# Zero-filling of the expert-output rows in DRAM: its extent, its source buffer, its place in the schedule and the waits around it

A Trainium2 kernel in raw Bass, reviewed for correctness before it was run.

## The reference

~~~python
import jax, jax.numpy as jnp
from jax import lax
import numpy as np
D_MODEL = 1024
BATCH = 1
SEQ = 512
DEPTH = 1
GRID_W = 64
D_CONV = 512
CONV_K = 31
NA_HEADS = 8
NA_HEAD_DIM = 64
D_NA = NA_HEADS * NA_HEAD_DIM
D_IN = 2 * D_CONV + 3 * D_NA
D_MIX = D_CONV + D_NA
WIN_H = 8
WIN_W = 16
QB = WIN_W
KBW = 2 * WIN_W
N_COL_BLOCKS = GRID_W // QB
N_EXPERTS = 32
TOP_K = 4
D_FF = D_MODEL
SWIGLU_LIMIT = 7.0
SWIGLU_ALPHA = 1.702
MOE_BLOCK = 128
EPS = 1e-5
kernel_name = "hybrid_conformer_conv_natten2d_moe_encoder"
def rmsnorm(x, g):
    xf = x.astype(jnp.float32)
    y = xf * lax.rsqrt(jnp.mean(xf * xf, axis=-1, keepdims=True) + EPS) * g.astype(jnp.float32)
    return y.astype(x.dtype)
def conformer_conv(a, g, conv_w, conv_b, ln_g, ln_b):
    u = a * jax.nn.sigmoid(g)
    u = lax.conv_general_dilated(
        u, conv_w[:, None, :].astype(u.dtype), window_strides=(1,),
        padding=[(CONV_K // 2, CONV_K // 2)],
        dimension_numbers=("NWC", "WIO", "NWC"),
        feature_group_count=D_CONV) + conv_b
    uf = u.astype(jnp.float32)
    mu = jnp.mean(uf, axis=-1, keepdims=True)
    var = jnp.mean(jnp.square(uf - mu), axis=-1, keepdims=True)
    un = (uf - mu) * lax.rsqrt(var + EPS) * ln_g.astype(jnp.float32) + ln_b.astype(jnp.float32)
    return jax.nn.silu(un).astype(a.dtype)
def neighbourhood_attention(q, k, v, rpb):
    B, S, H, Dh = q.shape
    rows = S // GRID_W
    kh = min(WIN_H, rows)
    scale = Dh ** -0.5
    qg = q.reshape(B, rows, N_COL_BLOCKS, QB, H, Dh)
    kg = k.reshape(B, rows, GRID_W, H, Dh)
    vg = v.reshape(B, rows, GRID_W, H, Dh)
    col = jnp.arange(GRID_W, dtype=jnp.int32).reshape(N_COL_BLOCKS, QB)
    c0 = jnp.clip(col - WIN_W // 2, 0, GRID_W - WIN_W)
    blk_start = jnp.clip(jnp.arange(N_COL_BLOCKS, dtype=jnp.int32) * QB - WIN_W // 2, 0, GRID_W - KBW)
    key_col = blk_start[:, None] + jnp.arange(KBW, dtype=jnp.int32)[None, :]
    col_valid = (key_col[:, None, :] >= c0[:, :, None]) & (key_col[:, None, :] < c0[:, :, None] + WIN_W)
    dcol_idx = jnp.clip(key_col[:, None, :] - col[:, :, None], -(WIN_W - 1), WIN_W - 1) + (WIN_W - 1)
    valid = col_valid[None, :, None, :, None, :]
    def row_fn(args):
        i, q_row = args
        r0 = jnp.clip(i - kh // 2, 0, rows - kh)
        k_slab = lax.dynamic_slice_in_dim(kg, r0, kh, axis=1)
        v_slab = lax.dynamic_slice_in_dim(vg, r0, kh, axis=1)
        k_blk = k_slab[:, :, key_col]
        v_blk = v_slab[:, :, key_col]
        s = jnp.einsum("bnqhd,brnkhd->bnhqrk", q_row, k_blk,
                       preferred_element_type=jnp.float32) * scale
        drow_idx = r0 + jnp.arange(kh, dtype=jnp.int32) - i + (WIN_H - 1)
        bias = rpb[:, drow_idx[None, None, :, None], dcol_idx[:, :, None, :]]
        s = s + jnp.moveaxis(bias, 0, 1)[None].astype(jnp.float32)
        s = jnp.where(valid, s, jnp.float32(-1e30))
        p = jax.nn.softmax(s.reshape(B, N_COL_BLOCKS, H, QB, kh * KBW), axis=-1)
        p = p.reshape(B, N_COL_BLOCKS, H, QB, kh, KBW).astype(v.dtype)
        return jnp.einsum("bnhqrk,brnkhd->bnqhd", p, v_blk)
    out = lax.map(row_fn, (jnp.arange(rows, dtype=jnp.int32), jnp.moveaxis(qg, 1, 0)))
    return jnp.moveaxis(out, 0, 1).reshape(B, S, H * Dh)
def mixer(xn, w_in, b_in, conv_w, conv_b, ln_g, ln_b, rpb, w_out, b_out):
    B, S, _ = xn.shape
    proj = jnp.einsum("bsd,de->bse", xn, w_in) + b_in
    glu_a, glu_g, q, k, v = jnp.split(
        proj, [D_CONV, 2 * D_CONV, 2 * D_CONV + D_NA, 2 * D_CONV + 2 * D_NA], axis=-1)
    conv_out = conformer_conv(glu_a, glu_g, conv_w, conv_b, ln_g, ln_b)
    na_out = neighbourhood_attention(q.reshape(B, S, NA_HEADS, NA_HEAD_DIM),
                                     k.reshape(B, S, NA_HEADS, NA_HEAD_DIM),
                                     v.reshape(B, S, NA_HEADS, NA_HEAD_DIM), rpb)
    mixed = jnp.concatenate([conv_out, na_out], axis=-1)
    return jnp.einsum("bse,ed->bsd", mixed, w_out) + b_out
def moe(xn, w_router, b_router, w_gate, b_gate, w_up, b_up, w_down, b_down):
    B, S, D = xn.shape
    T = B * S
    xt = xn.reshape(T, D)
    logits = (xt @ w_router + b_router).astype(jnp.float32)
    top_vals, top_idx = lax.top_k(logits, TOP_K)
    gates = jax.nn.softmax(top_vals, axis=-1)
    tk = T * TOP_K
    exp_flat = top_idx.reshape(tk)
    tok_flat = jnp.arange(tk, dtype=jnp.int32) // TOP_K
    gate_flat = gates.reshape(tk)
    order = jnp.argsort(exp_flat)
    s_exp, s_tok, s_gate = exp_flat[order], tok_flat[order], gate_flat[order]
    sizes = jnp.bincount(exp_flat, length=N_EXPERTS).astype(jnp.int32)
    offsets = jnp.cumsum(sizes) - sizes
    padded = (sizes + MOE_BLOCK - 1) // MOE_BLOCK * MOE_BLOCK
    pad_ends = jnp.cumsum(padded)
    pad_offsets = pad_ends - padded
    dest = pad_offsets[s_exp] + jnp.arange(tk, dtype=jnp.int32) - offsets[s_exp]
    cap = tk + N_EXPERTS * MOE_BLOCK
    n_blocks = cap // MOE_BLOCK
    tok_pad = jnp.zeros((cap,), jnp.int32).at[dest].set(s_tok)
    gate_pad = jnp.zeros((cap,), jnp.float32).at[dest].set(s_gate)
    blk_exp = jnp.minimum(
        jnp.searchsorted(pad_ends, jnp.arange(n_blocks, dtype=jnp.int32) * MOE_BLOCK, side="right"),
        N_EXPERTS - 1).astype(jnp.int32)
    x_blocks = xt[tok_pad].reshape(n_blocks, MOE_BLOCK, D)
    def expert_block(args):
        xb, e = args
        gt = jnp.minimum(xb @ w_gate[e] + b_gate[e], SWIGLU_LIMIT)
        up = jnp.clip(xb @ w_up[e] + b_up[e], -SWIGLU_LIMIT, SWIGLU_LIMIT)
        hdn = (up + 1.0) * (gt * jax.nn.sigmoid(SWIGLU_ALPHA * gt))
        return hdn @ w_down[e] + b_down[e]
    y = lax.map(expert_block, (x_blocks, blk_exp)).reshape(cap, D)
    y = y * gate_pad[:, None].astype(y.dtype)
    out = jax.ops.segment_sum(y, tok_pad, num_segments=T)
    return out.reshape(B, S, D)
def setup_inputs(seed: int = 0) -> dict:
    key = jax.random.key(seed)
    ks = jax.random.split(key, 22)
    def nrm(k, shape, scale):
        return jax.random.normal(k, shape, jnp.float32) * scale
    return {
        "x": nrm(ks[0], (BATCH, SEQ, D_MODEL), 1.0),
        "g_mix": 1.0 + nrm(ks[1], (DEPTH, D_MODEL), 0.02),
        "w_in": nrm(ks[2], (DEPTH, D_MODEL, D_IN), D_MODEL ** -0.5),
        "b_in": nrm(ks[3], (DEPTH, D_IN), 0.01),
        "conv_w": nrm(ks[4], (DEPTH, CONV_K, D_CONV), CONV_K ** -0.5),
        "conv_b": nrm(ks[5], (DEPTH, D_CONV), 0.01),
        "ln_g": 1.0 + nrm(ks[6], (DEPTH, D_CONV), 0.02),
        "ln_b": nrm(ks[7], (DEPTH, D_CONV), 0.01),
        "rpb": nrm(ks[8], (DEPTH, NA_HEADS, 2 * WIN_H - 1, 2 * WIN_W - 1), 0.02),
        "w_out": nrm(ks[9], (DEPTH, D_MIX, D_MODEL), D_MIX ** -0.5),
        "b_out": nrm(ks[10], (DEPTH, D_MODEL), 0.01),
        "g_ffn": 1.0 + nrm(ks[11], (DEPTH, D_MODEL), 0.02),
        "w_router": nrm(ks[12], (DEPTH, D_MODEL, N_EXPERTS), D_MODEL ** -0.5),
        "b_router": nrm(ks[13], (DEPTH, N_EXPERTS), 0.01),
        "w_gate": nrm(ks[14], (DEPTH, N_EXPERTS, D_MODEL, D_FF), D_MODEL ** -0.5),
        "b_gate": nrm(ks[15], (DEPTH, N_EXPERTS, D_FF), 0.01),
        "w_up": nrm(ks[16], (DEPTH, N_EXPERTS, D_MODEL, D_FF), D_MODEL ** -0.5),
        "b_up": nrm(ks[17], (DEPTH, N_EXPERTS, D_FF), 0.01),
        "w_down": nrm(ks[18], (DEPTH, N_EXPERTS, D_FF, D_MODEL), D_FF ** -0.5),
        "b_down": nrm(ks[19], (DEPTH, N_EXPERTS, D_MODEL), 0.01),
        "g_final": 1.0 + nrm(ks[20], (D_MODEL,), 0.02),
    }
def reference(x, g_mix, w_in, b_in, conv_w, conv_b, ln_g, ln_b, rpb, w_out, b_out,
              g_ffn, w_router, b_router, w_gate, b_gate, w_up, b_up, w_down, b_down, g_final):
    h = x
    for l in range(DEPTH):
        xn = rmsnorm(h, g_mix[l])
        h = h + mixer(xn, w_in[l], b_in[l], conv_w[l], conv_b[l], ln_g[l], ln_b[l],
                      rpb[l], w_out[l], b_out[l])
        xn = rmsnorm(h, g_ffn[l])
        h = h + moe(xn, w_router[l], b_router[l], w_gate[l], b_gate[l], w_up[l], b_up[l],
                    w_down[l], b_down[l])
    return rmsnorm(h, g_final)
_drawn_inputs = setup_inputs
def setup_inputs(seed=0):
    import zlib
    import numpy as np
    out = dict(_drawn_inputs(seed))
    spreads = {}
    factors = {'ln_b': 4.794,
     'rpb': 4.608,
     'b_gate': 8.0,
     'b_up': 8.0,
     'b_down': 8.0,
     'g_final': 8.702,
     'b_in': 2.667}
    for name, (base, spread) in spreads.items():
        noise = np.random.default_rng([zlib.crc32(name.encode()), seed]).standard_normal(out[name].shape)
        drawn = base * np.exp(spread * noise) if base else spread * noise
        out[name] = __import__('jax').numpy.asarray(drawn.astype(out[name].dtype))
    for name, factor in factors.items():
        out[name] = (out[name] * factor).astype(out[name].dtype)
    return out
~~~

## The kernel before

This version passed the check below.

Parts that the change does not touch are left out, as marked.

~~~python
import numpy as np
import concourse.bass as bass
from concourse import mybir
from contextlib import ExitStack
F32 = mybir.dt.float32
F32R = mybir.dt.float32r
BF16 = mybir.dt.bfloat16
I32 = mybir.dt.int32
U32 = mybir.dt.uint32
ALU = mybir.AluOpType
ACT = mybir.ActivationFunctionType
AX = mybir.AxisListType
P = 128
SEQ, D_MODEL = 512, 1024
GRID_W, N_ROWS = 64, 8
QB = 16
NQ = GRID_W // QB
D_CONV, CONV_K = 512, 31
PAD = CONV_K // 2
HEADS, HEAD_DIM = 8, 64
WIN_H, WIN_W = 8, 16
N_EXPERTS, TOP_K, D_FF = 32, 4, 1024
EPS = 1e-5
SWIGLU_LIMIT, SWIGLU_ALPHA = 7.0, 1.702
NEG = 1e30
KD = D_MODEL // P
CC = D_CONV // P
HALF = D_MODEL // 2
RPB_H, RPB_W = 2 * WIN_H - 1, 2 * WIN_W - 1
RPB_PITCH = 64
RUN = WIN_H * RPB_PITCH
CAP = 128
SMALL = CAP // 2
NO_TOKEN = 2 * SEQ
EXTRA = (SEQ - 1) // CAP
MAX_OVERFLOW = (SEQ * TOP_K - 1) // CAP
N_BLOCKS = N_EXPERTS + MAX_OVERFLOW
LATE = N_EXPERTS - 2
COLS = N_BLOCKS + 2 - N_BLOCKS % 2
NJ = NQ * TOP_K
UNITS = 7
PIECES, PIECE = 12, 2048
KPP = PIECE // D_MODEL
HIGH_RING = 4
AHEAD = HIGH_RING - 1
GATE, UP, DOWN = 0, 4, 8
RAW = D_MODEL
SILU_TOP = float(SWIGLU_ALPHA * SWIGLU_LIMIT / (1.0 + np.exp(-SWIGLU_ALPHA * SWIGLU_LIMIT)))
TAIL = 8 + PIECES * (N_EXPERTS - 1)
EXTRA_BASE = PIECES * N_EXPERTS
def encoder_kernel(nc, x, g_mix, w_in, b_in, conv_w, conv_b, ln_g, ln_b, rpb, w_out, b_out,
# ... lines 52 to 54 left out
    with ctx:
        def sem(name):
            return ctx.enter_context(nc.semaphore(name))
        rpb_pad = nc.dram_tensor("rpb_pad", [QB, HEADS * RPB_H + 1, RPB_PITCH], F32, kind="Internal").ap()
        xn2_rows = nc.dram_tensor("xn2_rows", [SEQ, D_MODEL], F32, kind="Internal").ap()
        y_rows = nc.dram_tensor("y_rows", [N_BLOCKS * CAP, D_MODEL], F32, kind="Internal").ap()
        free = [-(-nc.sbuf_base // 64) * 64]
        def area(name, shape, dt=F32):
            at = free[0]
            size = int(np.prod(shape[1:])) * (2 if dt == BF16 else 4)
            free[0] = at + -(-size // 128) * 128 if name == "area_u" else at + -(-size // 32) * 32
            return nc.alloc_sbuf_tensor_at(name, shape, dt, offset=at), at
        def sb(name, shape, dt=F32):
            return area(name, shape, dt)[0]
        def over(name, at, word, shape, dt=F32R):
            return nc.alloc_sbuf_tensor_at(name, shape, dt, offset=at + 4 * word)
        h = sb("h", [P, NQ, D_MODEL])
        ring, ring_at = area("ring", [P, UNITS, KD * HALF])
        area_a, a_at = area("area_a", [P, 4096])
        area_q, q_at = area("area_q", [P, 2048])
        area_k, k_at = area("area_k", [P, 2048])
# ... lines 76 to 90 left out
        hT_low = over("hT_low", m_at, 3072, [P, 2, 4 * CAP])
        xS = over("xS", k_at, 0, [P, KD, 2, SMALL])
        hS = over("hS", m_at, 2048, [P, KD, 2, SMALL])
        bias_u = over("bias_u", t_at, 1024, [P, D_MODEL])
        fold_d = over("fold_d", m_at, 1024, [SMALL, D_MODEL])
        gate_rows = over("gate_rows", q_at, 512, [P, NQ, P])
        gate_cols = over("gate_cols", v_at, 128, [P, NQ, P])
# ... lines 98 to 114 left out
        k_high = over("k_high", ring_at, 2 * 4096, [P, 4, KD, P])
        v_high = over("v_high", ring_at, 3 * 4096, [P, KD, HALF])
        win_low = [over(f"win_low{i}", ring_at, i * 4096, [P, KD, HALF]) for i in range(1, 6)]
        wout_low = [over(f"wout_low{i}", ring_at, p * 4096, [P, KD, HALF]) for i, p in enumerate((6, 1))]
        wout_high = [over(f"wout_high{i}", ring_at, p * 4096, [P, KD, HALF]) for i, p in enumerate((2, 3))]
        conv_high = over("conv_high", m_at, 0, [P, CC, SEQ])
        conv_low = [over(f"conv_low{i}", u_at, 512 * i, [P, SEQ]) for i in range(CC)]
        attn_high = over("attn_high", ring_at, 4 * 4096, [P, 4, SEQ])
        attn_low = over("attn_low", ring_at, 2048, [P, 4, SEQ])
        groups = [(1 + i % 2, i // 2) for i in range(8)] + [(3, c) for c in range(4)] + [(4, c) for c in range(4)]
        def split_parts(g):
            if g >= 16:
                ks = slice(2 * (g - 16), 2 * (g - 16) + 2)
                return unit(5)[:, ks, :], v_high[:, ks, :], win_low[4][:, ks, :]
            place, c = groups[g]
            cols = slice(c * P, (c + 1) * P)
            high = glu_high[:, g % 4] if g < 8 else q0_high[:, :, :] if g == 8 else (q_high, k_high)[place - 3][:, c]
            return unit(place)[:, :, cols], high, win_low[place - 1][:, :, cols]
        qT = area_q[:, :].rearrange("p (k t) -> p k t", k=4)
        kT = area_k[:, :].rearrange("p (k t) -> p k t", k=4)
        v_sb = area_v[:, :].rearrange("p (n f) -> p n f", n=NQ)
        u_pad = area_u[:, :].rearrange("p (c t) -> p c t", c=CC)
        mixedT = area_m[:, 0:2048].rearrange("p (k t) -> p k t", k=CC)
        xn_tile = area_q[:, :].rearrange("p (b d) -> p b d", b=2)
        gmix_row = area_k[:, 0:1024]
        zeros = area_t[:, 2112:2112 + HALF]
        sg = area_v[:, 0:1024].rearrange("p (b t) -> p b t", b=2)
        stage = area_m[:, 0:1024].rearrange("p (s q) -> p s q", s=8)
        raw_bias = area_m[:, 2048:3072].rearrange("p (b t) -> p b t", b=2)
        mask = area_m[:, 3072:3072 + 768]
        sq = area_u[:, 0:2048].rearrange("p (b t) -> p b t", b=CC)
        ln_rs = area_a[:, 1024:1536]
        convT_out = [area_u[:, 512 * c:512 * (c + 1)] for c in range(CC)]
        T_mid = area_t[:, 0:2048].rearrange("p (h t) -> p h t", h=HEADS)
        v_mix = area_t[:, 2048:3072].rearrange("p (n f) -> p n f", n=2)
        T_edge = ring[:, 0, :].rearrange("p (e h t) -> p h e t", h=HEADS, e=2)
        S_sb = area_m[:, 2048:2816].rearrange("p (b t) -> p b t", b=3)
        P_sb = area_m[:, 2816:3584].rearrange("p (b t) -> p b t", b=3)
        PT_sb = area_a[:, 0:512].rearrange("p (b t) -> p b t", b=2)
        O_sb = area_a[:, 512:1024]
        wr = area_t[:, 2048:2304].rearrange("p (k e) -> p k e", k=KD)
        br_row = area_t[:, 2304:2336]
        xn2 = area_a[:, :].rearrange("p (n d) -> p n d", n=NQ)
        xn2T = [a[:, :].rearrange("p (b k t) -> p b k t", b=2, k=KD) for a in (area_q, area_k)]
        gffn_row = area_v[:, 0:1024]
        gfin_row = area_a[:, 0:1024]
        down_stage = area_a[:, 0:1024]
        xg = area_m[:, 0:1024]
        row_order = [(0, n) for n in range(NQ)] + [(r, n) for n in range(NQ) for r in range(1, TOP_K)]
        row_buf = [xg] + [w_raw[i // 2][:, (i % 2) * D_MODEL:(i % 2 + 1) * D_MODEL] for i in range(8)]
        ROW_BUFS, ROW_SEMS = len(row_buf), 6
# ... lines 166 to 239 left out
        pair = [ctx.enter_context(nc.psum_tensor(f"pair{i}", [P, 1024], F32)) for i in range(4)]
# ... lines 241 to 270 left out
        bq_ready = sem("bq_ready")
        proj_done = sem("proj_done")
        act_evac = sem("act_evac")
        glu_ready = sem("glu_ready")
# ... lines 275 to 319 left out
        slot_ready = sem("slot_ready")
        zeros_ready = sem("zeros_ready")
        overflow_ready = sem("overflow_ready")
        xg_loaded = sem("xg_loaded")
# ... lines 324 to 342 left out
        up_bias_moved = sem("up_bias_moved")
        halves_zeroed = sem("halves_zeroed")
        sorted_ready = sem("sorted_ready")
        sorted_turned = sem("sorted_turned")
# ... lines 347 to 357 left out
        y_ready = sem("y_ready")
        y_stored = sem("y_stored")
        extra_stored = sem("extra_stored")
        rank_step = sem("rank_step")
# ... lines 362 to 385 left out
        KEYS = 2 * P
        OUT_BANKS = ((0, 1), (2, 3), (4, 6), (5, 7))
        PT_BANKS = (4, 6)
        ROUTE_BANKS = (4, 6, 5, 7)
        WOUT_PARTS = ((1, 2), (1, 3), (0, 2), (0, 3), (1, 0), (1, 1), (0, 0), (0, 1))
        TAP_STEPS = 18
        CENTRE_AT, SQUARE_AT, TURN_AT = 19, 20, 23
        MEAN_OF, VAR_OF = {14: 0, 15: 1, 17: 2, 18: 3}, {29: 0, 30: 1, 31: 2, 32: 3}
        next_tap, last_tap = [0] * CC, [0] * CC
        steps = [(n, hd) for n in range(NQ) for hd in range(HEADS)]
        NS = len(steps)
# ... lines 397 to 404 left out
        def _(sp):
# ... lines 406 to 410 left out
            for n in range(NQ):
                sp.wait_ge(x_loaded[n], 16)
            for i, col in enumerate((1, 0, 2, 3, 4)):
                sp.dma_start(unit(1 + i), win_v[:, :, col * HALF:(col + 1) * HALF]).then_inc(win_loaded[i], 16)
            spare = y_rows[LATE * CAP:, :].rearrange("(p i) (j f) -> p (i j) f", p=CAP, f=HALF)
            sp.wait_ge(rpb_stored, 16 * QB)
            copy_size = (HEADS * RPB_H + 1) * RPB_PITCH
            for pair in range(HEADS // 2):
                if pair:
                    sp.wait_ge(tables_ready, 8 * pair)
                for r in range(N_ROWS):
                    start = (2 * pair * RPB_H + WIN_H - 1 - r) * RPB_PITCH + QB - 1
                    src = bass.AP(rpb_pad.tensor, rpb_pad.offset + start,
                                  [[copy_size - 1, QB], [RPB_H * RPB_PITCH, 2], [1, RUN]])
                    sp.dma_start(raw_bias[r::N_ROWS, :, :], src).then_inc(raw_loaded, 16)
                if pair == 0:
                    sp.wait_ge(zeros_ready, 1)
                    sp.dma_start(spare, zeros[0:CAP].unsqueeze(1).to_broadcast([CAP, spare.shape[1], spare.shape[2]])).then_inc(halves_zeroed, 16)
                    halves = y_rows[0:LATE * CAP, :].rearrange("(m s i) (j f) -> (i j) m s f", s=4, i=SMALL, f=HALF)[:, :, 2, :]
                    sp.dma_start(halves, zeros.unsqueeze(1).to_broadcast([P, LATE // 2, HALF])).then_inc(halves_zeroed, 16)
            def load(i, e):
                sp.dma_start(w_raw[i][:, :], piece_src(i, e)).then_inc(raw_piece[i], 16)
            sp.wait_ge(proj_done, 12)
            sp.dma_start(unit(1), wout_v[:, :, HALF:]).then_inc(wout_loaded[1], 16)
            sp.wait_ge(proj_done, 20)
            sp.dma_start(unit(6), wout_v[:, :, 0:HALF]).then_inc(wout_loaded[0], 16)
            for i in range(3):
                load(i, 0)
            sp.wait_ge(wout_done, 2 * NQ)
            for i in range(3, 7):
                load(i, 0)
            sp.wait_ge(xn2_stored, 16 * NQ)
            sp.wait_ge(xn2_transposed, 2 * NQ)
            sp.wait_ge(xg_loaded, 16)
            for i in (7, 8, 9, 11):
                load(i, 0)
            def reload(i, e, at):
                sp.wait_ge(piece_used, at + 1)
                load(i, e)
            def expert_at(b):
                return sp.value_load(order[0:1, bass.ds(b, 1)], min_val=0, max_val=N_EXPERTS - 1)
            sp.wait_ge(order_ready, 1)
            second = expert_at(1)
            for i in range(GATE, DOWN):
                if i == UP:
                    sp.wait_ge(gate_rows_ready, 1)
                    load(10, 0)
# ... lines 458 to 481 left out
        def _(pool):
# ... lines 483 to 493 left out
            g.affine_select(out=before, in_=before, compare_op=ALU.is_gt, fill=0.0,
                            base=0, pattern=[[1, P]], channel_multiplier=-1).then_inc(consts_ready, 1)
            g.memset(zeros, 0.0).then_inc(zeros_ready, 1)
            g.memset(rpb_tile[:, :], 0.0).then_inc(rpb_zeroed, 1)
            g.iota(iota_i[:, :], [[QB, 3], [1, QB], [0, N_ROWS]], base=0, channel_multiplier=0).then_inc(iotas_ready, 1)
# ... lines 499 to 510 left out
                           rpb[0].rearrange("h a b -> (h a) b")).then_inc(rpb_tile_loaded, 16)
            def rstd_of(i, ready):
                g.tensor_scalar(ms[:, i:i + 1], ss[:, i:i + 1], 1.0 / D_MODEL, EPS, ALU.mult, ALU.add).then_inc(ms_ready, 1)
                pool.wait_ge(ms_ready, i + 1)
                g.tensor_tensor(rstd[:, i:i + 1], ms[:, i:i + 1], minus_half[:, :], ALU.pow).then_inc(rstd_ready, 1)
            for n in range(NQ):
                pool.wait_ge(ss_ready, n + 1)
                rstd_of(n, ss_ready)
            pool.wait_ge(rpb_tile_loaded, 16)
            for c in range(QB):
                pool.dma_start(rpb_pad[c], rpb_tile[:, :]).then_inc(rpb_stored, 16)
            pool.wait_ge(zeros_ready, 1)
            pool.dma_start(y_rows[0:1, :].rearrange("o (j f) -> o j f", f=HALF),
                           zeros[0:1].unsqueeze(1).to_broadcast([1, 2, HALF])).then_inc(y_stored, 16)
            pool.wait_ge(xn_ready, NQ)
            pool.wait_ge(tables_ready, 4 * HEADS)
            for n in range(NQ):
                pool.dma_start(h[:, n, :], row_bcast(b_out, D_MODEL), accum_op=ALU.add).then_inc(bout_added, 16)
            for n in range(NQ):
                pool.wait_ge(ss2_ready, n + 1)
                rstd_of(NQ + n, ss2_ready)
            def gather(b, first_row=0):
                if not (isinstance(b, int) and b == 0):
                    g.tensor_copy(tok_now[:, :], tok_tab[:, bass.ds(b, 1)])
                    pool.drain()
                g.indirect_dma_start(out=xg[first_row:CAP, :], out_offset=None, in_=xn2_rows,
                                     in_offset=bass.IndirectOffsetOnAxis(ap=tok_now[0:CAP - first_row, 0:1], axis=0),
                                     bounds_check=SEQ - 1, oob_is_err=False).then_inc(xg_loaded, 16)
            pool.wait_ge(table_ready, 1)
            pool.wait_ge(xn2_stored, 16 * NQ)
            pool.wait_ge(wout_done, 2 * NQ)
            gather(0)
            def select_in(e):
                g.tensor_copy(sel_in[:, :], is_expert[:, bass.ds(e, 1)].to_broadcast([P, CAP])).then_inc(sel_in_ready, 1)
            def select_half(e):
                g.tensor_copy(shift_sel[SMALL:, SMALL:], is_expert[SMALL:, bass.ds(e, 1)].to_broadcast([SMALL, SMALL])).then_inc(sel_in_ready, 1)
                pool.drain()
            def expert_at(b):
# ... lines 549 to 553 left out
            def store_used(b, first_row):
                pool.wait_ge(y_ready, b + 1)
                g.tensor_copy(place_now[:, :], place_tab[:, bass.ds(b, 1)])
                pool.drain()
                g.indirect_dma_start(out=y_rows, out_offset=bass.IndirectOffsetOnAxis(ap=place_now[0:CAP - first_row, 0:1], axis=0),
                                     in_=y_sb[first_row:CAP, :], in_offset=None,
                                     bounds_check=N_BLOCKS * CAP - 1, oob_is_err=False).then_inc(y_stored, 16)
            def pool_pass(j, odd, small, stores=True):
                gather_next(j + 2, SMALL if small else 0)
                e = expert_at(j + 2)
                pool.wait_ge(xg_loaded, 16 * (j + 3))
                if odd:
                    store_used(j - 1, 0)
                    pool.wait_ge(y_stored, 16 * (j + 1))
                pool.wait_ge(piece_used, PIECES * j + 8 + UP + 1)
                (select_half if small else select_in)(e)
                if stores and not odd:
                    store_used(j - 1, SMALL)
                    pool.wait_ge(y_stored, 16 * (j + 1))
            g.memset(shift_sel[:, 0:SMALL].bitcast(F32), 0.0)
            g.tensor_copy(shift_sel[0:SMALL, SMALL:], ident[0:SMALL, 0:SMALL])
            select_in(0)
            g.iota(place_base, [[2 * CAP, COLS // 2], [CAP + SMALL, 2]], base=0, channel_multiplier=1,
                   allow_small_or_imprecise_dtypes=True).then_inc(iotas_ready, 1)
            pool.wait_ge(table_ready, 2)
            gather_next(1, SMALL)
            pool.wait_ge(order_ready, 1)
            e = expert_at(1)
            pool.wait_ge(piece_used, UP + 1)
            pool.wait_ge(xg_loaded, 32)
            select_half(e)
            pool_pass(0, odd=False, small=False, stores=False)
            pool.wait_ge(late_rows_known, 3)
            pool_pass(1, odd=True, small=True)
            with pool.Fori(1, N_EXPERTS // 2 - 2) as jj:
                pool_pass(2 * jj, odd=False, small=False)
                pool_pass(2 * jj + 1, odd=True, small=True)
            pool_pass(N_EXPERTS - 4, odd=False, small=False)
            pool_pass(N_EXPERTS - 3, odd=True, small=False)
            pool.wait_ge(ranks_ready, 1)
            pool.wait_ge(halves_zeroed, 32)
            for k, (r, n) in enumerate(row_order):
                if k == 0:
                    pool.wait_ge(y_stored, 16 * (LATE - 1 + 1))
                    pool.wait_ge(xg_transposed, N_EXPERTS)
                elif k < ROW_BUFS:
                    pool.wait_ge(piece_used, PIECES * (N_EXPERTS - 2) + 8 + GATE + (k - 1) // 2 + 1)
                else:
                    pool.wait_ge(combined, k - ROW_BUFS + 1)
                if k == NQ:
                    store_used(N_EXPERTS - 3, SMALL)
                    pool.wait_ge(y_stored, 16 * (LATE + 1))
                if k >= ROW_SEMS:
                    pool.wait_ge(rows_back[k % ROW_SEMS], 16 * (k // ROW_SEMS))
                i = n * TOP_K + r
                g.indirect_dma_start(out=row_buf[k % ROW_BUFS], out_offset=None, in_=y_rows[0:(LATE if r else LATE - 1) * CAP, :],
                                     in_offset=bass.IndirectOffsetOnAxis(ap=slot_of_rank[:, i:i + 1], axis=0)).then_inc(rows_back[k % ROW_SEMS], 16)
            pool.wait_ge(overflow_ready, 2)
            trips = pool.value_load(n_ovf[0:1, 0:1], min_val=0, max_val=MAX_OVERFLOW)
            with pool.If(trips > 0):
# ... lines 614 to 620 left out
                pool.wait_ge(slot_ready, 1)
                pool.wait_ge(y_stored, 16 * (LATE + 1))
                pool.wait_ge(extra_stored, 16 * trips)
                g.tensor_tensor(slot[:, :], first_slot[:, :], pos_i[:, :], ALU.add).then_inc(slot_ready, 1)
                pool.wait_ge(slot_ready, 2)
                for i in range(NJ):
                    g.indirect_dma_start(out=y_tok[:, i, :], out_offset=None, in_=y_rows,
                                         in_offset=bass.IndirectOffsetOnAxis(ap=slot[:, i:i + 1], axis=0)).then_inc(extra_back[i // TOP_K], 16)
            for n in range(NQ):
# ... lines 630 to 632 left out
        def _(act):
# ... lines 634 to 655 left out
            def win_high_part(g):
                loaded, high, _ = split_parts(g)
                act.wait_ge(win_loaded[4 if g >= 16 else groups[g][0] - 1], 16)
                if 4 <= g < 8:
                    act.wait_ge(proj_done, g - 3)
                elif 9 <= g < 16:
                    act.wait_ge(proj_done, 8)
                elif g >= 16:
                    act.wait_ge(proj_done, 12)
                s.copy(high, loaded).then_inc(win_high_ready, 1)
            for g in range(4):
                win_high_part(g)
            act.wait_ge(cols_ready, 1)
            for c in range(CC):
                act.wait_ge(proj_done, 2 * c + 1)
                if c >= 2:
                    act.wait_ge(glu_ready, 4 * (c - 1))
# ... lines 673 to 678 left out
            for i in range(4):
                act.wait_ge(proj_done, 8 + i + 1)
                s.activation(qT[:, i, :], bank[i][:, :], ACT.Identity, bias=bq[:, i:i + 1], scale=-HEAD_DIM ** -0.5).then_inc(act_evac, 1)
                if i < 3:
# ... lines 683 to 686 left out
            for i in range(4):
                act.wait_ge(proj_done, 12 + i + 1)
                s.activation(kT[:, i, :], bank[i][:, :], ACT.Identity, bias=colT[:, 12 + i:13 + i]).then_inc(act_evac, 1)
            def exp_row(i):
# ... lines 691 to 695 left out
            def v_out(n):
                act.wait_ge(proj_done, 16 + n + 1)
                rows = slice(P // 2, P) if n < 2 else slice(0, P // 2)
                s.copy(v_mix[rows, n % 2, :], bank[4 + n][rows, :])
                s.copy(v_sb[:, n, :], bank[4 + n][:, :]).then_inc(act_evac, 1)
            def wout_high_part(p):
                half, c = WOUT_PARTS[p]
                act.wait_ge(wout_loaded[half], 16)
                ks = slice(2 * c, 2 * c + 2)
                s.copy(wout_high[half][:, ks, :], unit((6, 1)[half])[:, ks, :]).then_inc(wout_high_ready, 1)
            def attn_high_part(n):
                act.wait_ge(o_transposed, n + 1)
                for c in range(4):
                    s.activation(attn_high[:, c, n * P:(n + 1) * P], bank[5][:, c * P:(c + 1) * P], ACT.Identity,
                                 bias=colT[:, 16 + c:17 + c]).then_inc(attn_high_ready, 1)
            act.wait_ge(glu_ready, 16)
            act.wait_ge(tables_ready, 1)
            act.wait_ge(y_stored, 16)
            act.wait_ge(halves_zeroed, 32)
            for n in range(NQ - 1):
                v_out(n)
            for i in range(3):
                exp_row(i)
            v_out(NQ - 1)
            for i in range(1, NS + 7):
                if 3 <= i < NS:
                    exp_row(i)
                if i <= NS:
                    pT_out(i - 1)
                if 4 <= i < 20 and i % 2 == 0:
                    wout_high_part((i - 4) // 2)
                n = turned_at(i, 2)
                if n is not None:
                    attn_high_part(n)
                if SQUARE_AT <= i < SQUARE_AT + CC:
                    c = i - SQUARE_AT
                    act.wait_ge(centred, c + 1)
# ... lines 733 to 810 left out
            def rows_out(b, at, unstored=0):
                act.wait_ge(y_stored, 16 * (LATE + 1 if unstored else b + 1))
                act.wait_ge(piece_used, at)
                s.copy(y_sb[0:CAP, :], pair[2][0:CAP, :]).then_inc(y_ready, 1)
                if unstored:
                    act.wait_ge(y_ready, b + 1 - unstored)
                    act.dma_start(y_rows[bass.ds(b * CAP, CAP), :], y_sb[0:CAP, :]).then_inc(extra_stored, 16)
                    act.wait_ge(extra_stored, 16 * (b + 1 - N_EXPERTS))
            def rows_out_small(b, count):
                act.wait_ge(folded, count)
                s.copy(y_sb[SMALL:CAP, :], pair[2][SMALL:CAP, :]).then_inc(y_ready, 1)
            def fold_copy(to, of, at):
                act.wait_ge(piece_used, at)
                s.copy(to, of[0:SMALL, :]).then_inc(fold_copied, 1)
            def late_high_part(i, at, of):
                act.wait_ge(piece_used, at)
# ... lines 827 to 832 left out
            def silu_small(b, count):
                act.wait_ge(folded, count)
                s.activation(g_silu[SMALL:, :], pair[0][SMALL:CAP, :], ACT.Silu, scale=SWIGLU_ALPHA).then_inc(silu_done, 1)
            def turned():
                return pair[3][:, :].rearrange("p (b t) -> p b t", b=2)[:, :, 0:4 * CAP]
            def turned_small():
                return pair[3][:, :].rearrange("p (k t) -> p k t", k=KD)[:, :, SMALL:CAP]
            def hS_part(b):
                act.wait_ge(h_transposed, b + 1)
# ... lines 842 to 851 left out
            def act_even(j, h, last=False):
                base = PIECES * j + 8
                for i in range(PIECES):
# ... lines 855 to 864 left out
                    if i == 0 and not (isinstance(j, int) and j == 0):
                        act.wait_ge(y_stored, 16 * j)
                        fold_copy(fold_d[:, :], pair[2], base)
                    if i == 2:
# ... lines 869 to 871 left out
                    if not last and i == UP:
                        if isinstance(j, int) and j == 0:
                            act.wait_ge(up_bias_moved, 16)
                        fold_copy(bias_gu[0:SMALL, :], pair[0], base + UP)
                    if i == UP and not (isinstance(j, int) and j == 0):
                        rows_out_small(j - 1, 3 * h)
# ... lines 878 to 901 left out
            for i in range(DOWN):
                at = i + AHEAD
                high_part(at % DOWN, at // DOWN, at, RAW if at == DOWN else 0)
                if i == 3:
                    act.wait_ge(table_done, 2)
                    act.dma_start(bias_u[SMALL:, :].bitcast(F32), bias_gu[0:SMALL, :].bitcast(F32)).then_inc(up_bias_moved, 16)
                if i == UP:
                    silu(0, UP)
# ... lines 910 to 918 left out
            act_even(N_EXPERTS - 2, N_EXPERTS // 2 - 1, last=True)
            act.wait_ge(y_stored, 16 * (LATE + 1))
            late_high_part(0, TAIL, pair[2])
            high_last(3, TAIL + 3)
# ... lines 923 to 949 left out
        def _(dve):
# ... lines 951 to 999 left out
            def glu(c):
                dve.wait_ge(proj_done, 2 * c + 2)
                dve.wait_ge(act_evac, c + 1)
                dst = u_pad[:, c, PAD:PAD + SEQ].rearrange("p (r n q) -> p n r q", n=NQ, q=QB)
# ... lines 1004 to 1025 left out
            def tables(hd):
                if hd == 0:
                    dve.wait_ge(mask_step, 15)
                    dve.wait_ge(proj_done, 8)
                dve.wait_ge(raw_loaded, 16 * N_ROWS * (hd // 2 + 1))
                raw = raw_bias[:, hd % 2, :].rearrange("p (r w) -> p w r", r=N_ROWS)
# ... lines 1032 to 1070 left out
            def residual(n, half):
                dve.wait_ge(wout_done, 2 * n + half + 1)
                v.tensor_tensor(h[:, n, half * HALF:(half + 1) * HALF], h[:, n, half * HALF:(half + 1) * HALF],
                                bank[OUT_BANKS[n][half]][:, :], ALU.add).then_inc(h_ready, 1)
            dve.wait_ge(tables_ready, 4 * HEADS)
# ... lines 1076 to 1087 left out
            def normalise(n):
# ... lines 1089 to 1094 left out
                v.tensor_tensor(O_sb.rearrange("p (h d) -> p h d", d=HEAD_DIM),
                                bank[7][:, :].rearrange("p (h d) -> p h d", d=HEAD_DIM),
                                row_inv[:, n * HEADS:(n + 1) * HEADS].unsqueeze(2).to_broadcast([P, HEADS, HEAD_DIM]),
                                ALU.mult).then_inc(o_ready, 1)
            WOUT_AT = {24: 0, 26: 1, 28: 2, 30: 3}
# ... lines 1100 to 1114 left out
                    v.tensor_tensor(mixedT[:, c, :], mixedT[:, c, :], bank[5][:, :], ALU.subtract).then_inc(centred, 1)
                if i in WOUT_AT:
                    wout_low_part(WOUT_AT[i])
                if i == NS + 3:
                    dve.wait_ge(std_ready, 1)
                    for q in range(4):
                        v.reciprocal(ln_rs[:, q * P:(q + 1) * P], ln_rs[:, q * P:(q + 1) * P]).then_inc(ln_rs_ready, 1)
            dve.wait_ge(ln_rs_ready, 4)
            for c in range(CC):
                v.tensor_tensor(mixedT[:, c, :], mixedT[:, c, :], ln_rs, ALU.mult).then_inc(ln_scaled, 1)
            for p in range(4, 8):
                wout_low_part(p)
            for c in range(CC):
                dve.wait_ge(conv_high_ready, c + 1)
                v.tensor_tensor(conv_low[c][:, :], convT_out[c], conv_high[:, c, :].bitcast(F32),
                                ALU.subtract).then_inc(conv_low_ready, 1)
            def norm2(n):
                dve.wait_ge(rstd_ready, NQ + n + 1)
                v.scalar_tensor_tensor(xn2[:, n, :], h[:, n, :], rstd[:, NQ + n:NQ + n + 1], gffn_row,
                                       ALU.mult, ALU.mult).then_inc(xn2_ready, 1)
            def xn2T_first(n):
                dve.wait_ge(xn2_transposed, 2 * n + 1)
                v.tensor_copy(xn2T[n // 2][:, n % 2, 0:4, :],
                              bank[2 * (n % 2)][:, :].rearrange("p (k t) -> p k t", k=4)).then_inc(xn2T_dve, 1)
            def top(n):
                dve.wait_ge(logits_done, n + 1)
                v.tensor_tensor(logits[:, n, :], bank[ROUTE_BANKS[n]][:, 0:N_EXPERTS], br_row, ALU.add).then_inc(logits_ready, 1)
                dve.wait_ge(logits_ready, n + 1)
                v.max(top_val[:, n, :], logits[:, n, :]).then_inc(top_ready, 1)
                dve.wait_ge(top_ready, n + 1)
                v.max_index(top_idx[:, n, :], top_val[:, n, :], logits[:, n, :]).then_inc(route_step, 1)
            def low_part(i, at, raw=0):
                dve.wait_ge(high_ready, at + 1)
                v.tensor_tensor(w_low[i][:, raw:], w_raw[i][:, raw:], w_high[:, i % HIGH_RING, raw:].bitcast(F32),
                                ALU.subtract).then_inc(low_ready, 1)
            low_part(0, 0)
            dve.wait_ge(bias_high, 2)
# ... lines 1152 to 1189 left out
            def wide(ap, n):
                return ap.unsqueeze(2).to_broadcast([ap.shape[0], ap.shape[1], n])
            def across(ap, n):
                return ap.unsqueeze(1).to_broadcast([ap.shape[0], n, ap.shape[1]])
            def turned():
                return pair[3][:, :].rearrange("p (b t) -> p b t", b=2)[:, :, 0:4 * CAP]
# ... lines 1196 to 1201 left out
            then(v.tensor_tensor(exp_1h, across(iota_f[:, 0:N_EXPERTS], NJ), wide(place_j[:, :], N_EXPERTS), ALU.is_equal))
            with nc.allow_low_precision(reason="zeros and ones"):
                v.tensor_reduce(chosen[:, :, :], exp_1h.rearrange("p (n j) e -> p n e j", j=TOP_K), AX.X, ALU.add).then_inc(chosen_ready, 1)
            dve.wait_ge(chosen_ready, 1)
            v.tensor_tensor(first_tok[:, :, :], chosen[:, :, 0:1].to_broadcast([P, NQ, 2]), wide(tok_id[:, :], 2), ALU.mult)
            dve.wait_ge(rank_done, 1)
            v.tensor_tensor(first_pos[:, :, :], across(iota_f[:, 0:CAP], NQ),
                            bank[0][:, 0:NQ * 32].rearrange("p (n e) -> p n e", n=NQ)[:, :, 0:1].to_broadcast([P, NQ, CAP]),
                            ALU.is_equal).then_inc(onehots_ready, 1)
            then(v.tensor_copy(counts[:, :], bank[0][:, NQ * 32:NQ * 32 + 32]))
# ... lines 1212 to 1231 left out
            v.tensor_scalar(place_off, place_row, -31.0 * 1024, 31.0 * N_EXPERTS * 1024, ALU.mult, ALU.add)
            then(v.scalar_tensor_tensor(counts[:, :], small_row, float(SMALL), counts[:, :], ALU.mult, ALU.add))
            then(v.scalar_tensor_tensor(place_off, small_row, float(SMALL), place_off, ALU.mult, ALU.add))
            over = cmp[:, 0:EXTRA * N_EXPERTS].rearrange("p (i e) -> p i e", i=EXTRA)
            then(v.tensor_tensor(over, across(counts[:, :], EXTRA), wide(thresholds[:, :], N_EXPERTS), ALU.is_gt))
# ... lines 1237 to 1248 left out
            then(v.tensor_tensor(picked.rearrange("p (n j) e -> p n j e", j=TOP_K),
                                 exp_1h.rearrange("p (n j) e -> p n j e", j=TOP_K),
                                 rank_place.unsqueeze(2).to_broadcast([P, NQ, TOP_K, N_EXPERTS]), ALU.mult))
            then(v.tensor_reduce(packed_f, picked, AX.X, ALU.add))
            then(v.tensor_copy(packed_i[:, :], packed_f))
# ... lines 1254 to 1281 left out
            for i in range(2):
                for part, of in enumerate((gate_high, gate_low)):
                    v.scalar_tensor_tensor(blk_1h[:, :, COLS + 2 * i + part], blk[:, :], float(LATE + i), of[:, :].bitcast(F32),
                                           ALU.is_equal, ALU.mult).then_inc(late_gates_ready, 1)
            low_part(3, 3)
            low_part(4, 4)
            dve.wait_ge(table_done, 2)
            then(v.tensor_scalar(tok_tab[:, :], bank[5][0:CAP, 0:COLS], float(NO_TOKEN), None, ALU.add))
            v.tensor_scalar(tok_tab[0:SMALL, 1:LATE:2], bank[5][SMALL:CAP, 1:LATE:2], float(NO_TOKEN), None,
                            ALU.add).then_inc(table_ready, 1)
            def list_overflow():
# ... lines 1293 to 1454 left out
            ROW_AT = {0: 0, 4: 1, 6: 2, 7: 3, DOWN + 2: 4}
# ... lines 1456 to 1521 left out
        def _(pe):
# ... lines 1523 to 1546 left out
            for g in range(16):
# ... lines 1548 to 1555 left out
                for k in range(KD):
                    last = three_products(bank[g % 4][:, :], high[:, k, :], low[:, k, :], xnT_high[:, k, :], xnT_low[:, k, :], k)
                last.then_inc(proj_done, 1)
            def project_v(n):
                tokens = slice(n * P, (n + 1) * P)
                for k in range(KD):
                    if n == 0 and k % 2 == 0:
                        pe.wait_ge(win_low_dve, 17 + k // 2)
                    last = three_products(bank[4 + n][:, :], xnT_high[:, k, tokens], xnT_low[:, k, tokens], v_high[:, k, :],
                                          win_low[4][:, k, :], k)
                last.then_inc(proj_done, 1)
            def qk_pair(i):
                n = steps[i][0]
# ... lines 1569 to 1771 left out
            G_TO, U_TO, D_TO = ([bank[i][0:CAP, :], bank[i + 1][0:CAP, :]] for i in (0, 2, 4))
# ... lines 1773 to 1901 left out
_INS = ['x', 'g_mix', 'w_in', 'b_in', 'conv_w', 'conv_b', 'ln_g', 'ln_b', 'rpb', 'w_out', 'b_out', 'g_ffn',
        'w_router', 'b_router', 'w_gate', 'b_gate', 'w_up', 'b_up', 'w_down', 'b_down', 'g_final']
def kernel(**inputs):
# ... lines 1905 to 1910 left out
    for name in _INS:
        a = _np.ascontiguousarray(inputs[name])
        arrays[f"in_{name}"] = a
        args.append(nc.dram_tensor(f"in_{name}", a.shape, _mybir.dt.from_np(a.dtype), kind="ExternalInput").ap())
    args.append(nc.dram_tensor("out_0", (1, SEQ, D_MODEL), F32, kind="ExternalOutput").ap())
# ... lines 1916 to 1919 left out
~~~

## The change

The strided clear of the unused half of every odd block in `y_rows` is replaced by one contiguous clear of all rows below `LATE * CAP`. That clear moves out of the bias-table phase to the attention phase, where the SP queue has less urgent work. A second zero row, `zero_rows`, is placed in `area_a` once the projections have released it, so `zeros` in `area_t` can be given up sooner. Waits are added so that the clear ends before the first expert rows are stored and before `xn2` reuses the space.

~~~diff
--- before.py
+++ after.py
@@ -137,8 +137,9 @@
         mixedT = area_m[:, 0:2048].rearrange("p (k t) -> p k t", k=CC)
         xn_tile = area_q[:, :].rearrange("p (b d) -> p b d", b=2)
         gmix_row = area_k[:, 0:1024]
         zeros = area_t[:, 2112:2112 + HALF]
+        zero_rows = area_a[:, 2048:2048 + HALF]
         sg = area_v[:, 0:1024].rearrange("p (b t) -> p b t", b=2)
         stage = area_m[:, 0:1024].rearrange("p (s q) -> p s q", s=8)
         raw_bias = area_m[:, 2048:3072].rearrange("p (b t) -> p b t", b=2)
         mask = area_m[:, 3072:3072 + 768]
@@ -425,18 +426,21 @@
                     sp.dma_start(raw_bias[r::N_ROWS, :, :], src).then_inc(raw_loaded, 16)
                 if pair == 0:
                     sp.wait_ge(zeros_ready, 1)
                     sp.dma_start(spare, zeros[0:CAP].unsqueeze(1).to_broadcast([CAP, spare.shape[1], spare.shape[2]])).then_inc(halves_zeroed, 16)
-                    halves = y_rows[0:LATE * CAP, :].rearrange("(m s i) (j f) -> (i j) m s f", s=4, i=SMALL, f=HALF)[:, :, 2, :]
-                    sp.dma_start(halves, zeros.unsqueeze(1).to_broadcast([P, LATE // 2, HALF])).then_inc(halves_zeroed, 16)
             def load(i, e):
                 sp.dma_start(w_raw[i][:, :], piece_src(i, e)).then_inc(raw_piece[i], 16)
             sp.wait_ge(proj_done, 12)
             sp.dma_start(unit(1), wout_v[:, :, HALF:]).then_inc(wout_loaded[1], 16)
             sp.wait_ge(proj_done, 20)
             sp.dma_start(unit(6), wout_v[:, :, 0:HALF]).then_inc(wout_loaded[0], 16)
             for i in range(3):
                 load(i, 0)
+            sp.wait_ge(zeros_ready, 2)
+            sp.wait_ge(halves_zeroed, 16)
+            sp.wait_ge(y_stored, 16)
+            blocks = y_rows[0:LATE * CAP, :].rearrange("(p i) (j f) -> p (i j) f", p=P, f=HALF)
+            sp.dma_start(blocks, zero_rows.unsqueeze(1).to_broadcast([P, blocks.shape[1], HALF])).then_inc(halves_zeroed, 16)
             sp.wait_ge(wout_done, 2 * NQ)
             for i in range(3, 7):
                 load(i, 0)
             sp.wait_ge(xn2_stored, 16 * NQ)
@@ -525,8 +529,10 @@
             pool.wait_ge(xn_ready, NQ)
             pool.wait_ge(tables_ready, 4 * HEADS)
             for n in range(NQ):
                 pool.dma_start(h[:, n, :], row_bcast(b_out, D_MODEL), accum_op=ALU.add).then_inc(bout_added, 16)
+            pool.wait_ge(proj_done, 20)
+            g.memset(zero_rows, 0.0).then_inc(zeros_ready, 1)
             for n in range(NQ):
                 pool.wait_ge(ss2_ready, n + 1)
                 rstd_of(NQ + n, ss2_ready)
             def gather(b, first_row=0):
@@ -583,8 +589,9 @@
             pool.wait_ge(xg_loaded, 32)
             select_half(e)
             pool_pass(0, odd=False, small=False, stores=False)
             pool.wait_ge(late_rows_known, 3)
+            pool.wait_ge(halves_zeroed, 32)
             pool_pass(1, odd=True, small=True)
             with pool.Fori(1, N_EXPERTS // 2 - 2) as jj:
                 pool_pass(2 * jj, odd=False, small=False)
                 pool_pass(2 * jj + 1, odd=True, small=True)
@@ -710,9 +717,9 @@
                                  bias=colT[:, 16 + c:17 + c]).then_inc(attn_high_ready, 1)
             act.wait_ge(glu_ready, 16)
             act.wait_ge(tables_ready, 1)
             act.wait_ge(y_stored, 16)
-            act.wait_ge(halves_zeroed, 32)
+            act.wait_ge(halves_zeroed, 16)
             for n in range(NQ - 1):
                 v_out(n)
             for i in range(3):
                 exp_row(i)
@@ -1129,8 +1136,10 @@
                 v.tensor_tensor(conv_low[c][:, :], convT_out[c], conv_high[:, c, :].bitcast(F32),
                                 ALU.subtract).then_inc(conv_low_ready, 1)
             def norm2(n):
                 dve.wait_ge(rstd_ready, NQ + n + 1)
+                if n == 2:
+                    dve.wait_ge(halves_zeroed, 32)
                 v.scalar_tensor_tensor(xn2[:, n, :], h[:, n, :], rstd[:, NQ + n:NQ + n + 1], gffn_row,
                                        ALU.mult, ALU.mult).then_inc(xn2_ready, 1)
             def xn2T_first(n):
                 dve.wait_ge(xn2_transposed, 2 * n + 1)
~~~

## The check

The check is the build for the chip, then a run in the instruction-level simulator with its race detector on. The run must end, and the outputs must be finite and agree with the reference within bounds. The ways it can end:

A. it passes
B. a data race: two accesses to the same memory (SBUF, PSUM or DRAM) that nothing orders, a PSUM bank conflict among them
C. a semaphore race: a wait that different increments can meet, or an increment or clear that is not ordered with a wait and can change what the wait sees
D. deadlock or hang: instructions wait on each other for ever, whether the build finds the cycle, the simulator stops, or the run times out
E. NaN or inf turns up in an output or on the way
F. wrong values: finite, but they differ from the reference by more than the check allows
G. a read of memory that was never written or still holds another tile's data, or an access out of bounds
H. the build refuses the kernel: no space, an operand or instruction that the hardware rules do not allow, or a check of the builder such as low-precision accumulation
I. the chip stops the program with an error

## The review, before the run

**Source buffer `zero_rows`, words 2048 to 2559 of `area_a`.** This place deserves the least trust, because `area_a` has many tenants.
- The visible attention-phase tenants are `PT_sb` (0–511), `O_sb` (512–1023) and `ln_rs` (1024–1535). None overlaps.
- `gfin_row` and `down_stage` use 0–1023.
- `xn2` covers all 4096 words. Row 2 is words 2048–3071, so only `xn2[:, 2, :]` meets the new buffer. `norm2` waits `halves_zeroed` 32 at `n == 2`, before that write.
- An earlier tenant is probably a transposed `xn` operand of the projections, which PE reads. Pool waits `proj_done` 20 before the memset. The count is 16 groups plus four `project_v` calls, so 20 means every projection has finished. SP already uses the same wait before overwriting `unit(6)`.
- Open point: the Scalar code that feeds `ss2_ready` is not shown. If its squares use `xn2[:, n, :]` as a throwaway output, row 2 would be written without the new wait, which would be a race.

**Memset to DMA.** The memset increments `zeros_ready` to 2, and SP waits for 2. The first increment comes from the `zeros` memset on Pool. Pool itself waits for 1 before going on, so the values cannot be confused.

**Old source `zeros`, overwritten by `v_mix` (`area_t` 2048–3071).** Its remaining readers are the `spare` DMA and Pool's one-row DMA. ACT waits `halves_zeroed` 16 and `y_stored` 16 before `v_out`. Lowering 32 to 16 fits, because the large clear no longer reads `zeros`.

**`halves_zeroed` counts.** `spare` gives 16 and the new clear gives 16 more. SP waits for 16 before issuing the second, so increments of two DMAs in flight never mix. ACT's 16 can mean only `spare`. The waits for 32 on DVE and Pool mean both.

**DRAM rows.**
- The clear covers rows 0–3839 and `spare` starts at row 3840, so they are disjoint.
- Row 0 is also cleared by Pool's early DMA. SP waits `y_stored` 16, and no other `y_stored` increment can come sooner.
- The first expert store is `store_used(0, 0)` in `pool_pass(1)`, since pass 0 has `stores=False`. Pool now waits 32 just before it. Later stores and the final gathers follow in Pool order.
- ACT's extra stores go to blocks from `N_EXPERTS` on, inside `spare`. They also follow `y_stored` waits that come after Pool's 32.

**Hang.**
- DVE at `norm2(2)` needs the SP clear. SP needs Pool's memset. Pool needs `tables_ready` 32 and `proj_done` 20.
- Both of those precede `norm2` on their engines. SP issued its raw-bias and input-weight loads earlier, and also `wout`.
- SP issues the clear before its `wout_done` wait, so no cycle closes. Pool's second-norm work comes after the projections anyway.

**Shapes and build.**
- `(p i) (j f) -> p (i j) f` with p=128 and f=512 gives i=30, j=2. The strides 1024 and 512 merge into 60 steps of 512. `spare` already uses the same form.
- The source broadcast is [128, 60, 512] with a step of 0. Only the source repeats, and the Trainium skill's DMA page allows that.
- That is about 7680 runs of 2 KiB. With 128 partitions outermost they spread over 16 engines, about 480 each, far below that page's limit of 65,535.

**Values.** Only zeros are written to these rows before the clear, and every expert row is stored after it. The old cleared halves are a subset of the new region. No arithmetic changes and no row loses its initialisation.

**Cost.** The clear grows from about 3.9 MB to 15.7 MB. It may delay weight loads or `norm2(2)`, which affects time only.

Chances: A 0.79, B 0.11, C 0.02, D 0.03, E 0.01, F 0.01, G 0.01, H 0.01, I 0.01.

Forecast: A

## The result

The version passed the check. It also gave the right result on a Trainium2 chip.

## An earlier try

An earlier version of this change failed with a data race:

~~~text
RaceCondition: Single-core race (core 0)
WRITE(area_a_51) without proper synchronization with prior op READ(area_a_51) that updates halves_zeroed to 32, but this WRITE only waited on halves_zeroed >= 16. The prior op is SDMA packets on HWDGE queue of SP (qSPDynamicHW) engines 0,1,2,3,4,5,6,7,8,9,10,11,12,13,14,15 (#49 on engine 0).
Prior Instruction I-231 :  SP DMACopy wait:S[y_stored]>=16 out=[dt.float32@y_rows_set:[[512, 7680], [1, 1], [1, 512]]] in=[dt.float32@area_a_51_set+2048:[[4096, 128], [0, 60], [1, 512]]] queue=qSPDynamicHW mode=Copy oob_is_err=True cce_op=AluOpType.bypass single_packet=False ant_dge_precooked=False  update:S[halves_zeroed]+=16
Current Instruction I-2688 : DVE TensorScalarPtr wait:S[rstd_ready]>=7 out=[dt.float32@area_a_51_set+2048:[[4096, 128], [1, 1024]]] in=[dt.float32@h_49_set+2048:[[4096, 128], [1, 1024]], dt.float32@rstd_161_set+6:[[12, 128], [1, 1]], dt.float32@area_v_54_set:[[2048, 128], [1, 1024]]] op0=AluOpType.mult reverse0=False op1=AluOpType.mult reverse1=False apply_transpose=False is_tensor_scalar_addr=False is_scalar_tensor_tensor=True is_tensor_tensor_scan=False negate_second_output=False  update:S[xn2_ready]++1
~~~

From that version to this one:

~~~diff
--- before.py
+++ after.py
@@ -1131,18 +1131,20 @@
                 v.tensor_tensor(mixedT[:, c, :], mixedT[:, c, :], ln_rs, ALU.mult).then_inc(ln_scaled, 1)
             for p in range(4, 8):
                 wout_low_part(p)
             for c in range(CC):
                 dve.wait_ge(conv_high_ready, c + 1)
                 v.tensor_tensor(conv_low[c][:, :], convT_out[c], conv_high[:, c, :].bitcast(F32),
                                 ALU.subtract).then_inc(conv_low_ready, 1)
             def norm2(n):
                 dve.wait_ge(rstd_ready, NQ + n + 1)
+                if n == 2:
+                    dve.wait_ge(halves_zeroed, 32)
                 v.scalar_tensor_tensor(xn2[:, n, :], h[:, n, :], rstd[:, NQ + n:NQ + n + 1], gffn_row,
                                        ALU.mult, ALU.mult).then_inc(xn2_ready, 1)
             def xn2T_first(n):
                 dve.wait_ge(xn2_transposed, 2 * n + 1)
                 v.tensor_copy(xn2T[n // 2][:, n % 2, 0:4, :],
                               bank[2 * (n % 2)][:, :].rearrange("p (k t) -> p k t", k=4)).then_inc(xn2T_dve, 1)
             def top(n):
                 dve.wait_ge(logits_done, n + 1)
                 v.tensor_tensor(logits[:, n, :], bank[ROUTE_BANKS[n]][:, 0:N_EXPERTS], br_row, ALU.add).then_inc(logits_ready, 1)
~~~

## Which parts matter

Each of these was run through the same check:

- the change without its part at lines 439 to 439 (from `sp.wait_ge(wout_done, 2 * NQ)`) of the kernel before: deadlocked ("DeadlockException: Deadlock detected! / simulate(): machine quiescent with 19 timeline(s) still parked — deadlock: /   core 0 I-1512: parked on SemWait { wait: SyncWait { sync_type: semaphore, id: 179, ant_name: Some("h_ready"), wait_mode: sem_ge_imm, wait_value: Some(8), wait_reg: None }, receive_overhead_ns: 4 }")
- the change without its part at lines 529 to 529 (from `for n in range(NQ):`) of the kernel before: deadlocked ("DeadlockException: Deadlock detected! / simulate(): machine quiescent with 19 timeline(s) still parked — deadlock: /   core 0 I-1514: parked on SemWait { wait: SyncWait { sync_type: semaphore, id: 179, ant_name: Some("h_ready"), wait_mode: sem_ge_imm, wait_value: Some(8), wait_reg: None }, receive_overhead_ns: 4 }")
- the change without its part at lines 714 to 1133 (from `act.wait_ge(halves_zeroed, 32)`) of the kernel before: passed the check

## Why

**`xn2[:, 2, :]` over `zero_rows`.** The new buffer is words 2048 to 2559 of `area_a`. `xn2` row 2 is words 2048 to 3071 of the same area, and DVE writes it in `norm2(2)`. In the passing version `dve.wait_ge(halves_zeroed, 32)` stands before that write, and 32 is reached only when both clears have landed.

**The earlier try decides this point.** It lacked only those two lines, and the detector reported a race. The current instruction waits on `rstd_ready` 7, which is `NQ + n + 1` with n = 2, and writes 1024 words at offset 2048. The prior instruction is the large clear, reading the same offset with a repeat of 60.

**What else can order it.** The tool says the write "only waited on halves_zeroed >= 16", which matches ACT's relaxed `act.wait_ge(halves_zeroed, 16)` reaching DVE through later semaphores. One run left out the edits in lines 714 to 1133. It kept ACT's wait at 32, had no wait in `norm2`, and passed. So ACT's 32 was enough order for this write in that run, probably through ACT's attention work on which DVE depends. The change lets ACT go at 16, so DVE must wait for itself.

**The chain of waits.** In code order Pool does its `bout_added` DMAs, waits `proj_done` 20, runs the memset, and only then handles the second-norm statistics. SP waits `zeros_ready` 2 and issues the clear before its `wout_done` wait. DVE waits 32 in `norm2(2)`.
- Without SP's part, `halves_zeroed` stops at 16, so DVE can never pass `norm2(2)`.
- Without the memset part, `zeros_ready` stops at 1, SP parks ahead of the clear, and DVE parks the same way.

Both runs deadlocked, and the printed parked wait is `h_ready` 8. `residual` gives eight increments in all if it is called once for each half of each of the four values of n; its calls are left out. A reading that fits is that `norm2(2)` precedes the last `residual` in DVE's order, so the eighth increment stays behind the stopped DVE. The DVE calls that would show this order are left out, and the other parked waits are not printed.

That reading names a slip, not run: a memset after Pool's `ss2_ready` loop. Pool would wait for statistics of the last rows, which need the last `residual`, behind `norm2(2)`, behind the clear, behind the memset.

**Old source.** `v_mix` covers `zeros`. ACT's waits at `halves_zeroed` 16 and `y_stored` 16 cover its two DMA readers. SP issues the second clear only after `sp.wait_ge(halves_zeroed, 16)`, so 16 can mean only `spare`.

**DRAM rows.** The clear covers rows 0 to 3839 and `spare` starts at 3840. SP waits `y_stored` 16 for Pool's clear of row 0, and the printed DMA carries that wait. The first expert store, in `pool_pass(1)`, follows `pool.wait_ge(halves_zeroed, 32)`.

**Not settled.** No run removed Pool's new 32, SP's `y_stored` wait or Pool's `proj_done` wait alone. Pool's 32 may be redundant: Pool already waits `xn2_stored` for all four row groups before `gather(0)`, and those rows presumably follow `norm2(2)`. Which earlier data of `area_a` the `proj_done` wait protects cannot be read from the visible lines.

## On a chip

The version also gave the right result on a Trainium2 chip, though a right result there does not rule out a rare timing of the DMA completions. The Trainium skill's page "DMA: Bandwidth & Descriptors" says that only the full count of 16 means the data landed and that two DMAs in flight can fill each other's count. SP's wait at 16 before the second clear excludes that here for `halves_zeroed`, which rests on the code.

## The review in hindsight

The forecast was right. The deciding step was "only `xn2[:, 2, :]` meets the new buffer. `norm2` waits `halves_zeroed` 32 at `n == 2`, before that write." The earlier try shows that this wait alone separates the passing version from a race at exactly that place. The hang section followed the chain Pool memset, SP clear, DVE, and both deadlocked runs confirm its links.

Something was left unsaid at a step that was itself right: "Lowering 32 to 16 fits, because the large clear no longer reads `zeros`." It judged ACT's wait only by the buffer that ACT overwrites. ACT's 32 can also carry order on to DVE's later write of `xn2`, as the run that kept it at 32 without the `norm2` wait shows. The conclusion stood because the `norm2` wait was found separately, but the review did not say that lowering one wait made the other necessary.

The open point about the code feeding `ss2_ready` was fair, since those lines are left out. The detector reported no race there in the passing run.

## What to carry to other kernels

When a wait is lowered or moved, look beyond the buffer it stands beside: later engines may be ordered only through it, as the race in the earlier try and the pass with ACT's 32 kept show together. When a DMA source is moved into shared memory, list every later tenant by word range and find a wait for that DMA's full count ahead of each overlapping write. When a new wait is added in the middle of an engine's work, trace the chain that raises its semaphore; leaving out either producer here stopped the whole kernel.
